# A change to a kernel

A Trainium2 kernel in raw Bass. Each change is traced through the code before it is run; then its result is given, and at the end why.

## The inputs

From the reference program:

~~~python
D_MODEL = 1024
BATCH = 1
SEQ = 512
DEPTH = 1
CHUNK = 64
Q_BLOCK = 128
PLE_DIM = 256
D_MIX = D_MODEL
D_ATTN = D_MIX // 2
D_CONV = D_MIX - D_ATTN
N_HEADS_A = 4
HEAD_DIM_V = D_ATTN // N_HEADS_A
HEAD_DIM_QK = HEAD_DIM_V // 2
CONV_WIDTH = 3
N_IN_PARTS = 8
D_IN = 4 * D_ATTN + 4 * D_CONV
EPS = 1e-6
SUBLN_EPS = 1e-5
DEPTH_2 = 2
N_MIXERS = 2
FOURIER_GROUPS = 4
FOURIER_GROUP_DIM = D_MODEL // FOURIER_GROUPS
RET_HEADS = 4
RET_QK_DIM = D_MODEL // RET_HEADS
RET_V_DIM = 2 * RET_QK_DIM
RET_CHUNK = 128
ROPE_BASE = 10000.0
D_FF = -(-8 * D_MODEL // (3 * 256)) * 256
_drawn_inputs = setup_inputs
def setup_inputs(seed=0):
    out = dict(first_inputs(seed))
    for name, value in second_inputs(seed + 1).items():
        if name != "x":
            out[name + "_2"] = value
    return out
def setup_inputs(seed=0):
    import zlib
    import numpy as np
    out = dict(_drawn_inputs(seed))
    spreads = {}
    factors = {'lambda_k1': 4.164,
     'lambda_q2': 4.39,
     'subln_gain': 6.354,
     'post_norm_gain': 4.275,
     'ple_norm_gain': 7.597,
     'b_ada_2': 5.312,
     'norm_mix_g_2': 44.333,
     'norm_ffn_g_2': 8.0,
     'final_norm_g_2': 8.049,
     'b_ada_final_2': 4.289}
    for name, (base, spread) in spreads.items():
        noise = np.random.default_rng([zlib.crc32(name.encode()), seed]).standard_normal(out[name].shape)
        drawn = base * np.exp(spread * noise) if base else spread * noise
        out[name] = __import__('jax').numpy.asarray(drawn.astype(out[name].dtype))
    for name, factor in factors.items():
        out[name] = (out[name] * factor).astype(out[name].dtype)
    return out
~~~

## The kernel

This version passes the check below. Parts that the changes do not touch are left out, as marked.

~~~python
import concourse.bass as bass
from concourse import mybir
from contextlib import ExitStack
P = 128
S = 512
D = 1024
KD = D // P
NH = 4
FF = 2816
FT = FF // P
NF = S // 2 + 2
HALF = (12, FT - 12)
TB = S // P
RING = 4
# ... lines 15 to 20 left out
SPLIT = {4: (6, 7), 5: (7,), 6: (4, 5, 6, 7), 7: (7,)}
# ... lines 22 to 33 left out
def gemm_order(K, M, ks=None, first_outer=True):
    ks = list(ks or range(K))
    out = []
    m0 = 0
    if first_outer:
        m0 = 4
        out += [(k, m) for k in ks[:-2] for m in range(4)]
        out += [(k, m) for m in range(4) for k in ks[-2:]]
    return out + [(k, m) for m in range(m0, M) for k in ks]
ATT_KS = (0, 1, 2, 4, 5, 6, 7, 3)
CH = {}
# ... lines 45 to 52 left out
TI = {}
# ... lines 54 to 60 left out
BANK, TURN = [], []
# ... lines 62 to 65 left out
    BANK[_t] = (0, 1, 2, 5, 6, 3, 4)[(_t - TI["out"]) % 7]
# ... lines 67 to 71 left out
    BANK[_t] = (_t - TI["ret"]) % 7
# ... lines 73 to 75 left out
AUX = {}
# ... lines 77 to 80 left out
    AUX[_name] = _c
# ... lines 82 to 95 left out
def build(nc, W, ADA, XT, PT, COLS, DIST, ROPE, DECAY, OUT):
    fp32, f32r = mybir.dt.float32, mybir.dt.float32r
    ALU, ACT, AX = mybir.AluOpType, mybir.ActivationFunctionType, mybir.AxisListType
    ctx = ExitStack()
    with ctx:
        def sb(name, shape, dt=fp32):
            return ctx.enter_context(nc.sbuf_tensor(name, shape, dt))
        def sem(name):
            return ctx.enter_context(nc.semaphore(name))
# ... lines 105 to 109 left out
        X = sb("X", [P, KD, S])
        a_hi = sb("a_hi", [P, KD, S], f32r)
        a_lo = sb("a_lo", [P, KD, S], f32r)
        b_hi = sb("b_hi", [P, 12, S], f32r)
        b_lo = sb("b_lo", [P, 12, S], f32r)
        sq = sb("sq", [P, 2, S])
        sqsum = sb("sqsum", [P, S])
# ... lines 117 to 123 stand in the diff
        rcol = sb("rcol", [P, TB])
        shift_hl = sb("shift_hl", [P, KD, 2], f32r)
        corr = sb("corr", [P, 2 * NH])
        scr = sb("scr", [P, 9216])
        banks = ctx.enter_context(nc.psum_tensor("banks", [P, 8, 512], fp32))
        aux = banks[:, 7, :]
# ... lines 130 to 132 left out
        zero, eps6, eps5, neglam, gsub = (small[:, n:n + 1] for n in range(5))
# ... lines 134 to 145 left out
        Q, K, VB, ZA, dist, bias = (area(n) for n in range(6))
# ... lines 147 to 150 left out
        lamt = scr[:, 15 * S:15 * S + 256]
        MIX, E = area(0, 8), area(8, 8)
# ... lines 153 to 158 stand in the diff
        HD = area(4, 2)
        FM = area(0, 4)
# ... lines 161 to 176 left out
        const = sem("const")
# ... lines 178 to 181 left out
        aux_ready, aux_free = sem("aux_ready"), sem("aux_free")
        sq_ready, sq_added, r_ready = sem("sq_ready"), sem("sq_added"), sem("r_ready")
        res_done = sem("res_done")
        h_ready, h_hi, a_ready = sem("h_ready"), sem("h_hi"), sem("a_ready")
        lam_in, lam_e = sem("lam_in"), sem("lam_e")
        za_t, sc_ready, sc_read, nm_ready, ex_ready, w_ready = (
            sem(n) for n in ("za_t", "sc_ready", "sc_read", "nm_ready", "ex_ready", "w_ready"))
        v_hi, wt_hi, pv_ready, o_copied, o_sq, o_r, o_out, mix_hi, mix_ready = (
# ... lines 190 to 195 stand in the diff
            sem(n) for n in ("gt_s", "xh", "xl", "shift_hi", "shift_ready"))
        z_hi, f_low, f_sum, f_hi, f_ready = (sem(n) for n in ("z_hi", "f_low", "f_sum", "f_hi", "f_ready"))
        half_ready, half_read, half_sq, half_sum, half_stats, half_ln, half_r = (
            sem(n) for n in ("half_ready", "half_read", "half_sq", "half_sum", "half_stats", "half_ln", "half_r"))
        half_h, half_hi, half_a, half_scaled, half_done, fin = (
            sem(n) for n in ("half_h", "half_hi", "half_a", "half_scaled", "half_done", "fin"))
        hid_t, hid_hi, hid_ready = (sem(n) for n in ("hid_t", "hid_hi", "hid_ready"))
        x_scaled, x_done = sem("x_scaled"), sem("x_done")
        rot, rot_hi, rot_ready, v_mean, vv_hi, v_ready, gg_t, pd, pd_hi, y_sq, y_qs, y_r, y_f, y_hi, y_ready = (
            sem(n) for n in ("rot", "rot_hi", "rot_ready", "v_mean", "vv_hi", "v_ready", "gg_t", "pd", "pd_hi",
                             "y_sq", "y_qs", "y_r", "y_f", "y_hi", "y_ready"))
        out_done = sem("out_done")
# ... lines 208 to 214 left out
            return slice(7 * P, 8 * P) if s == 3 else slice(S * s, S * s + S - P * s)
        NORMS = dict(pre=0, post=1, ple=2, four=3, ffn0=4, rnorm=5, ffn1=6, final=7)
# ... lines 217 to 223 stand in the diff
            n = SPLIT[v].index(m)
            return banks[:, BANK[front_tile[v] + n] if v in front_tile else 6, FRONT]
# ... lines 226 to 237 left out
        flat = At()
        @block.sync
        def _(sp):
# ... lines 241 to 292 left out
            until(CH["up1a"] + 10)
            turns(2 * KD // 4, 4, 1)
# ... lines 295 to 304 stand in the diff
                pool.wait_ge(whi, at("chunk", c + 1))
                for q in range(QUARTERS):
                    part = slice(q * QW, (q + 1) * QW)
                    pool.tensor_tensor(w_lo[:, c % RING, part], w_raw[:, c % RING, part],
                                       w_hi[:, c % RING, part].bitcast(fp32), ALU.subtract).then_inc(wlo, 1)
# ... lines 310 to 326 left out
        def _(act):
            act.dma_start(cols[:, early_cols], COLS[:, early_cols]).then_inc(cols_in, 16)
            def split_w(at, c, first=False, free=False):
                if c >= N_CHUNK:
                    return
                act.wait_ge(raw_in[c % RING], at("slot", 16 * (c // RING + 1)))
                if not first and not free:
                    act.wait_ge(w_used, at("chunk", c - RING + 1))
                act.activation(w_hi[:, c % RING, :], w_raw[:, c % RING, :], ACT.Copy).then_inc(whi, 1)
# ... lines 336 to 356 left out
            def front_rsqrt(v):
                act.wait_ge(half_stats, v - 3)
                act.activation(rinv[:, FRONT], aux[:, FRONT], ACT.Ln, bias=eps6, scale=1.0 / D).then_inc(half_ln, 1)
                act.wait_ge(half_ln, v - 3)
                act.activation(rinv[:, FRONT], rinv[:, FRONT], ACT.Exp, scale=-0.5).then_inc(half_r, 1)
            def back_rsqrt(u):
                act.wait_ge(aux_ready, u + 1)
                act.activation(rinv[:, BACK], aux[:, BACK], ACT.Ln, bias=eps6, scale=1.0 / D).then_inc(aux_free, 1)
                act.wait_ge(aux_free, u + 1)
# ... lines 366 to 372 stand in the diff
                    hi(m, FRONT)
                split_squares(v)
# ... lines 375 to 406 left out
            for m in range(KD):
                act.wait_ge(x_in[m], 16)
                act.activation(a_hi[:, m, :], X[:, m, :], ACT.Identity, bias=zero,
                               scale=col("pre", m)).then_inc(h_hi, 1)
# ... lines 411 to 433 left out
            t0, c0 = TI["body"], CH["body"]
# ... lines 435 to 448 left out
            with act.Fori(0, NH) as i:
# ... lines 450 to 474 left out
                act.activation(b_hi[:, bass.ds(i + 4, 1), :].rearrange("p a s -> p (a s)"), tmp[:, 0, :], ACT.Copy,
                               scale=0.5).then_inc(mix_hi, 1)
# ... lines 477 to 484 left out
            c0, t0 = CH["out"], TI["out"]
# ... lines 486 to 506 left out
            for m in range(KD):
# ... lines 508 to 510 left out
                if m == 1:
                    split_w(flat, CH["ple"] + 4)
                if m == 4:
                    split_w(flat, CH["ple"] + 5)
# ... lines 515 to 520 stand in the diff
                        residual_made(act, v, m)
                    else:
                        wait_read(act, flat, t0)
                    dst = banks[:, BANK[t0 + m], :] if m else sqsum[:, :]
                    act.activation(dst, X[:, m, :], ACT.Square).then_inc(sq_ready, 1)
# ... lines 526 to 529 left out
            def gate_post(m):
                act.wait_ge(x_new, KD + m + 1)
                dst = banks[:, BANK[t0 + m], :] if m else sqsum[:, :]
                act.activation(dst, X[:, m, :], ACT.Square).then_inc(sq_ready, 1)
                ins = act.activation(XH[:, m, :], X[:, m, :], ACT.Identity, bias=zero,
                                     scale=gs[:, KD + m:KD + m + 1])
                if m:
                    ins.then_inc(xh, 1)
                else:
                    read_out(ins, t0)
# ... lines 540 to 545 stand in the diff
                if n == 3:
                    for m in range(4):
# ... lines 548 to 558 left out
            act.wait_ge(aux_ready, AUX["four"] + 1)
            act.activation(rcol[:, :], aux[:, 0:TB], ACT.Ln, bias=eps6, scale=1.0 / D).then_inc(aux_free, 1)
            act.wait_ge(aux_free, AUX["four"] + 1)
            act.activation(rcol[:, :], rcol[:, :], ACT.Exp, scale=-0.5).then_inc(r_ready, 1)
            act.wait_ge(r_ready, NORMS["four"] + 1)
            c0, t1 = CH["dft1"], TI["dft1"]
            for z in range(2 * NH):
# ... lines 566 to 574 stand in the diff
            c0, t0 = CH["dft2"], TI["dft2"]
            for g in range(NH):
# ... lines 577 to 590 left out
            c0, t0 = CH["fout"], TI["fout"]
# ... lines 592 to 630 left out
            def down_last(K, m):
                order = gemm_order(K, KD)
# ... lines 633 to 646 left out
            def head(at, c, t):
                for n in range(3):
                    split_w(at, c + n + 4)
                for n in range(5):
# ... lines 651 to 656 left out
                    if n:
                        act.wait_ge(v_mean, at("four", n))
                        act.activation(b_hi[:, 3 + n, :], VR[:, (n - 1) % 2, :], ACT.Identity,
                                       bias=vmean[:, n - 1:n]).then_inc(vv_hi, 1)
# ... lines 661 to 666 left out
                for n in range(4):
                    act.wait_ge(pd, at("four", n + 1))
                    act.activation(b_hi[:, 8 + n, :], tmp[:, n % 2, :], ACT.Copy).then_inc(pd_hi, 1)
                split_w(at, c + 4)
                gate(1, t + 5)
                for n in range(4):
                    wait_read(act, at, t + 6 + n)
                    if n >= 3:
                        act.wait_ge(y_qs, at("three", n - 2))
# ... lines 676 to 689 stand in the diff
            RB = dict(chunk=16, slot=64, tile=28, bank=4, aux=1, four=4, three=3, one=1)
            act.dma_start(DEC, DECAY[0]).then_inc(dec_in, 16)
            keys_queries(flat, CH["ret"], TI["ret"])
            head(flat, CH["ret"] + 4, TI["ret"] + 4)
            c0, t0 = CH["retbody"], TI["retbody"]
            with act.Fori(0, NH - 1) as i:
                at = Head(i, **RB)
                act.dma_start(DEC, DECAY[bass.ds(i + 1, 1), :, :].rearrange("a p n -> (a p) n")).then_inc(dec_in, 16)
                keys_queries(at, c0, t0)
                for n in range(4):
# ... lines 700 to 712 stand in the diff
            front_rsqrt(7)
            def finish(m, scaled, part, done):
                act.wait_ge(scaled, m + 1)
                act.activation(X[:, m, part], X[:, m, part], ACT.Identity, bias=vector(12)(m)).then_inc(done, 1)
# ... lines 717 to 722 left out
            for m in range(4, KD):
                finish(m, half_scaled, FRONT, half_done)
# ... lines 725 to 731 stand in the diff
            def link(ins, at=flat):
                linked[0] += 1
                ins.then_inc(link_s, 1)
                dve.wait_ge(link_s, at("link", linked[0]))
            steps = [0]
            def ada(at=flat, k=1):
                for _ in range(k):
# ... lines 739 to 743 left out
                    if f == 0:
                        ins = dve.tensor_scalar(ada_acc[:, :], src, cact[:, 0:1], None, ALU.mult)
                    else:
                        dve.wait_ge(ada_sum, at("ada", a))
                        ins = dve.scalar_tensor_tensor(out=ada_acc[:, :], in0=src, scalar=cact[:, f:f + 1],
                                                       in1=ada_acc[:, :], op0=ALU.mult, op1=ALU.add)
                    ins.then_inc(ada_sum, 1)
            def ada_out(u, g, at=flat, bank=None):
# ... lines 752 to 763 left out
                else:
                    for n, half in enumerate((bank, 7)):
                        turned = banks[:, half, :].rearrange("p (f q) -> p f q", q=P // 2)
                        ins = dve.tensor_reduce(ada_col[:, KD * n:KD * n + KD], turned, AX.X, ALU.add)
                    link(ins, at)
# ... lines 769 to 775 stand in the diff
                    dve.wait_ge(sq_added, added(v) + m - 1)
                dve.tensor_tensor(sqsum[:, :], sqsum[:, :], sq[:, m % 2, :], ALU.add).then_inc(sq_added, 1)
            def front_tile_made(v, m, g):
                dve.wait_ge(half_ready, SPLIT_AT[v] + SPLIT[v].index(m) + 1)
# ... lines 780 to 787 left out
            def add_full(v, t0, m):
                dve.wait_ge(sq_ready, 8 * v + m + 1)
                wait_read(dve, flat, t0 + m - 1)
                read_out(dve.tensor_tensor(sqsum[:, :], sqsum[:, :], banks[:, BANK[t0 + m], :], ALU.add), t0 + m)
            def add_front(v, t0, m):
# ... lines 793 to 798 left out
                dve.tensor_tensor(sqsum[:, FRONT], sqsum[:, FRONT], front_of(v, m), ALU.add).then_inc(half_sum, 1)
            def add_back(v, t0, m):
                dve.wait_ge(sq_ready, 8 * v + m + 1)
# ... lines 802 to 810 stand in the diff
                low, full = [half_h, half_hi, half_a], [h_ready, h_hi, a_ready]
                def mult(m, part):
                    base = KH * (a - 1) if part is FRONT else 8 * a
# ... lines 814 to 826 stand in the diff
                    back_tile_made(v, t0, 4, g)
                    add_back(v, t0, 4)
# ... lines 829 to 871 left out
            def residual(at, t, m, g, kept=False):
                wait_tile(dve, at, t)
                ins = dve.scalar_tensor_tensor(out=X[:, m, :], in0=banks[:, BANK[t], :],
                                               scalar=mod[:, KD * g + m:KD * g + m + 1], in1=X[:, m, :],
                                               op0=ALU.mult, op1=ALU.add)
                if kept:
                    ins.then_inc(res_done, 1)
                else:
                    read_out(ins, t)
            def residuals(t0, ms, g, v):
                for m in ms:
                    residual(flat, t0 + m, m, g, m > 0)
                    if m > 1:
                        add_full(v, t0, m - 1)
# ... lines 886 to 892 stand in the diff
            dve.wait_ge(cols_in, 16)
            def raw_low(m):
                dve.wait_ge(h_hi, m + 1)
                dve.scalar_tensor_tensor(out=a_lo[:, m, :], in0=X[:, m, :], scalar=col("pre", m),
                                         in1=a_hi[:, m, :].bitcast(fp32), op0=ALU.mult,
                                         op1=ALU.subtract).then_inc(a_ready, 1)
            def add_raw_square(m, done):
                dve.wait_ge(sq_ready, m + 1)
# ... lines 901 to 918 left out
            link(dve.tensor_scalar(gple, col("ple", 0, KD), 0.5, None, ALU.mult))
# ... lines 920 to 948 left out
            def weights_lo(at, b):
                n = (b + 1) * P
                dve.wait_ge(wt_hi, at("unit", b + 1))
                src = aux[:, 0:min(n, 3 * P)].rearrange("p (s q) -> p s q", q=P)
                ins = dve.tensor_tensor(query_block(b_lo, b), src, query_block(b_hi, b).bitcast(fp32), ALU.subtract)
                if b == 3:
                    last = key_row(3)
                    ins = dve.tensor_tensor(key_rows(b_lo)[:, last], aux[:, 3 * P:S],
                                            key_rows(b_hi)[:, last].bitcast(fp32), ALU.subtract)
                ins.then_inc(aux_free, 1)
# ... lines 959 to 967 left out
            with dve.Fori(0, NH) as i:
# ... lines 969 to 1001 left out
                for j in (1, 2):
                    link(dve.scalar_tensor_tensor(out=tmp[:, 0, :], in0=G[:, j:j + S], scalar=tap[j],
                                                  in1=tmp[:, 0, :], op0=ALU.mult, op1=ALU.add), at)
                    if j == 1:
# ... lines 1006 to 1013 stand in the diff
                read_out(dve.scalar_tensor_tensor(out=sq[:, 1, :], in0=tmp[:, 1, :], scalar=1.0, in1=banks[:, 3, :],
                                                  op0=ALU.add, op1=ALU.mult), t0 + 7)
                wait_read(dve, at, t0 + 7)
                dve.tensor_tensor(tmp[:, 0, :], tmp[:, 0, :], sq[:, 1, :], ALU.mult).then_inc(cv_out, 1)
                ada(at, 1)
                dve.wait_ge(mix_hi, at("two", 1))
                dve.wait_ge(cv_out, at("one", 1))
# ... lines 1021 to 1053 left out
            t1 = TI["ple"]
# ... lines 1055 to 1059 left out
            for m in range(KD):
                wait_read(dve, flat, t0 + m)
                link(dve.tensor_tensor(tmp[:, m % 2, :], MIX[:, m, :], rinv[:, :], ALU.mult))
                dve.scalar_tensor_tensor(out=X[:, m, :], in0=tmp[:, m % 2, :], scalar=col("post", m), in1=X[:, m, :],
                                         op0=ALU.mult, op1=ALU.add).then_inc(x_new, 1)
                if m:
                    xg_lo(m - 1)
                if m == 2:
                    ada_out(AUX["ada4"], 4)
# ... lines 1069 to 1074 stand in the diff
            scale_columns(1, col("mix", 0, KD), 1)
            for m in range(4, KD):
                wait_read(dve, flat, t1 + m)
# ... lines 1078 to 1097 left out
            for m in range(KD):
# ... lines 1099 to 1102 left out
                dve.tensor_tensor(X[:, m, :], X[:, m, :], bank, ALU.add).then_inc(x_new, 1)
# ... lines 1104 to 1107 left out
            add_gate_square(KD - 1)
            xg_low(KD - 1)
# ... lines 1110 to 1117 stand in the diff
                                                   op0=ALU.mult, op1=ALU.subtract)
                read_out(ins, td + z)
            dve.wait_ge(aux_ready, AUX["fshift"] + 1)
# ... lines 1121 to 1123 left out
            dve.tensor_reduce(corr[0:1, NH:2 * NH], parts[0:1, :, 2:4], AX.X, ALU.add).then_inc(aux_free, 1)
# ... lines 1125 to 1268 left out
            def head(at, t):
# ... lines 1270 to 1298 left out
                def add_sq(n):
                    dve.wait_ge(y_sq, at("four", n + 1))
                    if n >= 2:
                        dve.wait_ge(y_qs, at("three", n - 1))
                    dve.tensor_tensor(sqsum[:, :], sqsum[:, :], sq[:, n % 2, :], ALU.add).then_inc(y_qs, 1)
                for n in range(4):
                    wait_tile(dve, at, t + 6 + n)
                    read_out(dve.tensor_copy(Y[:, n, :], banks[:, BANK[t + 6 + n], :]), t + 6 + n)
# ... lines 1307 to 1312 stand in the diff
                    link(dve.tensor_tensor(GG[:, n, :], GG[:, n, :], Y[:, n, :], ALU.mult), at)
                def normed(n):
                    dve.tensor_tensor(Y[:, n, :], GG[:, n, :], rinv[:, :], ALU.mult).then_inc(y_f, 1)
                def y_low(n):
                    dve.wait_ge(y_hi, at("four", n + 1))
                    dve.scalar_tensor_tensor(out=b_lo[:, 8 + n, :], in0=Y[:, n, :], scalar=0.5,
                                             in1=b_hi[:, 8 + n, :].bitcast(fp32), op0=ALU.mult,
                                             op1=ALU.subtract).then_inc(y_ready, 1)
                product(0, t)
                product(1, t + 5)
                dve.wait_ge(y_r, at("one", 1))
# ... lines 1324 to 1332 stand in the diff
                normed(3)
                y_low(3)
# ... lines 1335 to 1374 left out
        def _(pe):
            pos = [0, 0]
            def chunk_begins(at, width, fine=False, waits=True):
                c, q = pos
                slot = c % RING
# ... lines 1380 to 1411 left out
            def split_tiles(v, t0, ks, rhs, ready):
# ... lines 1413 to 1425 left out
                for m in SPLIT[v]:
                    out = banks[:, BANK[t0 + m], BACK]
                    wait_bank(flat, t0 + m)
                    for n, k in enumerate(ks):
                        signals = w_used if kept[m, k][0] and kept_before(kept, m, k) else None
                        mm = part_mul(out, kept[m, k], rhs(k), BACK, n == 0, n == len(ks) - 1, signals)
# ... lines 1432 to 1438 stand in the diff
                return list(kept)[0] != (m, k)
# ... lines 1440 to 1449 stand in the diff
                for part in (FRONT, BACK):
                    his, los = (half_hi, half_a) if part is FRONT else (h_hi, a_ready)
# ... lines 1452 to 1480 left out
            def gemm(at, t0, M, ks, rhs, ready=None, first_outer=True, hook=None, norm=None, begun=0, split=None,
                     signal=tile_ready):
                seen, opened = set(), set()
                order = gemm_order(len(ks), M, ks, first_outer)
                n_of = {}
                if begun:
                    order = order[4 * begun:]
                    opened = set(range(4))
                    n_of = {m: begun for m in range(4)}
                if split:
                    order = [(k, m) for k, m in order if m not in SPLIT[split]]
                if norm is not None:
                    pe.wait_ge(first_hi, 1)
                    pe.wait_ge(h_hi, KD * norm + 1)
                    x_hi, x_lo = rhs(ks[0])
                    weights = [chunk_begins(at, P, waits=False) for m in range(4)]
                    for m, (_, hi, lo) in enumerate(weights):
                        pe.matmul(banks[:, BANK[t0 + m], :], hi, x_hi, start=True, stop=False)
                        opened.add(m)
                        n_of[m] = 1
                    ready(ks[0])
                    seen.add(ks[0])
                    for m, (_, hi, lo) in enumerate(weights):
                        pe.matmul(banks[:, BANK[t0 + m], :], hi, x_lo, start=False, stop=False)
                    for m, (_, hi, lo) in enumerate(weights):
                        if m % 2 == 0:
                            pe.wait_ge(wlo, m // 2 + 1)
                        pe.matmul(banks[:, BANK[t0 + m], :], lo, x_hi, start=False, stop=False)
                for n, (k, m) in enumerate(order):
                    if norm is not None and n < 4:
                        continue
                    if ready and k not in seen:
                        seen.add(k)
                        ready(k)
                    if m not in opened:
                        opened.add(m)
                        wait_bank(at, t0 + m)
                        n_of[m] = 0
                    hi, lo = rhs(k)
                    n_of[m] += 1
                    mul(at, BANK[t0 + m], hi, lo, n_of[m] == 1, n_of[m] == len(ks), n_of[m] == len(ks), signal,
                        norm is not None)
                    if hook:
                        hook(n)
                if split:
                    split_tiles(split, t0, ks, rhs, ready if ready else lambda k: None)
            def rhs_a(k):
                return a_hi[:, k, :], a_lo[:, k, :]
            def rhs_b(k):
                return b_hi[:, k, :], b_lo[:, k, :]
# ... lines 1531 to 1549 stand in the diff
                for f in range(KD):
                    mm = pe.matmul(aux[:, f:f + 1], ada_acc[:, f * P:(f + 1) * P], ones[:, 0:1], start=True, stop=True)
                mm.then_inc(aux_ready, 1)
            def ada_wait(at, u, g):
                pe.wait_ge(ada_sum, at("ada", KD * (g + 1)))
                pe.wait_ge(aux_free, at("aux", u))
            def ada_turn(bank):
                for f in range(KD):
                    for n, half in enumerate((bank, 7)):
                        rows = slice(n * P // 2, (n + 1) * P // 2)
                        out = banks[:, half, f * P // 2:(f + 1) * P // 2]
                        mm = pe.transpose(out, ada_acc[rows, f * P:(f + 1) * P], ident[rows, rows])
# ... lines 1562 to 1568 stand in the diff
                if b == 0:
                    wait_read(pe, at, t0)
# ... lines 1571 to 1613 left out
            def body_tail(at, n):
                if n == 2:
                    values(at)
                if n == 9:
                    pe.wait_ge(o_sq, at("one", 1))
                    stats(at, A0 + 5)
                if n == 13:
                    ada_wait(at, A0 + 6, 0)
                if n == 14:
# ... lines 1623 to 1629 stand in the diff
                    scores(flat, 0)
            gemm(flat, t0, 4, range(KD), rhs_a, lambda k: pe.wait_ge(a_ready, k + 1), hook=first_hook, norm=0,
# ... lines 1632 to 1651 left out
            def out_hook(n):
                body_tail(last, n)
                if n == 31:
                    pe.wait_ge(aux_free, AUX["body"] + 7 * NH)
            gemm(flat, TI["out"], KD, ATT_KS, rhs_b, mix_wait, hook=out_hook)
            pe.wait_ge(p_ready, 1)
            def gemm_e(t0):
                for m in range(KD):
# ... lines 1660 to 1675 stand in the diff
            def rinv_columns():
                wait_read(pe, flat, TI["gate"] + KD - 1)
                pe.wait_ge(aux_free, AUX["four"])
                for tt in range(TB):
                    mm = pe.matmul(aux[:, tt:tt + 1], sqsum[:, tt * P:(tt + 1) * P], ones[:, 0:1], start=True, stop=True)
                mm.then_inc(aux_ready, 1)
# ... lines 1682 to 1716 left out
            td, t1 = t0, TI["dft2"]
            c0 = CH["dft2"]
            begun = set()
            def table(g, tt, cos):
                c, half = c0 + 2 * cos + tt // 2, tt % 2
# ... lines 1722 to 1806 left out
            def token_major(at, t0):
                for k in range(KD):
                    for tt in range(TB):
# ... lines 1810 to 1818 left out
                        pe.matmul(out, a_lo[:, k, c], wh, start=False, stop=False)
                        mm = pe.matmul(out, a_hi[:, k, c], wh, start=False, stop=(k == KD - 1))
# ... lines 1821 to 1828 stand in the diff
                gemm(at, t, 1, range(KD), rhs_a, None, False)
                ts = t + 1
                for s in range(TB):
                    wait_bank(at, ts + s)
                    if s == 0:
                        pe.wait_ge(rot_ready, at("four", 4))
# ... lines 1835 to 1843 left out
                for n in range(4):
                    wait_bank(at, t + 6 + n)
                    out = banks[:, BANK[t + 6 + n], :]
                    for s in range(TB):
                        if n == 0:
                            wait_read(pe, at, ts + s)
                        c = slice(n * P, (n + 1) * P)
                        pe.matmul(out, b_lo[:, 4 + s, c], b_hi[:, 8 + s, :], start=(s == 0), stop=False)
# ... lines 1852 to 1858 stand in the diff
            head(flat, TI["ret"] + 4)
            PER = dict(chunk=16, tile=28, bank=4, aux=1, four=4, three=3, one=1)
# ... lines 1861 to 1872 left out
def weight_stream(w_in, w_out, w_ple_proj, w_ple_gate, w_fourier_out, w_ret_in, w_ret_out, w_ffn_in, w_ffn_out, dfts):
# ... lines 1874 to 1878 left out
    def gemm(w, K, M, ks=None, first_outer=True, k0=0, cols=None):
        for k, m in gemm_order(K, M, ks, first_outer):
            tile(w, k0 + k, cols[m] if cols else m * P)
# ... lines 1882 to 1891 left out
    def swiglu(layer):
        k0 = 0
        for n_hid in HALF:
            for b in range(n_hid // 2):
                f = k0 + 2 * b
                cols = [f * P, FF + f * P, (f + 1) * P, FF + (f + 1) * P]
# ... lines 1898 to 1921 left out
    scale = (S * 256) ** -0.5
# ... lines 1923 to 1956 left out
    cols = np.concatenate([
        vec(a["pre_norm_gain"][0]), vec(a["post_norm_gain"][0]), vec(a["ple_norm_gain"][0]),
        vec(a["final_norm_g_2"]), vec(a["subln_gain"][0]), conv, vec(a["c_2"][0]), vec(a["b_ada_2"].reshape(-1)),
        vec(a["b_ada_final_2"]), vec(a["norm_mix_g_2"].reshape(-1)), vec(a["norm_ffn_g_2"].reshape(-1)),
        np.broadcast_to(lam, (P, 256)), np.broadcast_to(slopes, (P, NH)), np.eye(P, dtype=np.float32),
    ], 1)
# ... lines 1963 to 1969 left out
    build(nc, OUT=out, **aps)
    r = run(nc, [{f"in_{k}": v for k, v in data.items()}], core_ids=[0])
    return r.results[0]["out"].transpose(2, 1, 0).reshape(1, S, D)
~~~

## The check

Each version is built for the chip and then run in the instruction-level simulator with its race detector on. The run must end, and the outputs must be finite and agree with the reference within bounds. A version can fail by a data race, a semaphore race, a deadlock, NaN or inf, wrong values, a read of memory that it has not written, or a refusal by the build. The simulator fills memory that was never written with NaN and refuses most reads of bytes that still belong to an earlier tile.

## Change 1, to the kernel above

~~~diff
--- before.py
+++ after.py
@@ -117,7 +117,8 @@
         rinv = sb("rinv", [P, S])
         tmp = sb("tmp", [P, 2, S])
         cols = sb("cols", [P, NCOL])
-        ones = sb("ones", [P, P])
+        ones_r = sb("ones_r", [P, P], f32r)
+        ones = ones_r[:, :].bitcast(fp32)
         small = sb("small", [P, 80])
         mod = sb("mod", [P, N_ADA * KD])
         gs = sb("gs", [P, 5 * KD])
@@ -153,6 +154,8 @@
         PV = scr[:, 16 * S:18 * S]
         XH, XL = b_hi, b_lo
         RPRE, RPRE2 = area(16), area(17)
+        def normed_of(m, part):
+            return tmp[:, m % 2, part] if part is FRONT else banks[:, 4 + m % 2, part]
         KQ = ada_raw[:, :, :].rearrange("p a (b s) -> p (a b) s", s=S)
         T2 = area(0, 2)
         SG = area(2, 2)
@@ -190,6 +193,7 @@
             sem(n) for n in ("v_hi", "wt_hi", "pv_ready", "o_copied", "o_sq", "o_r", "o_out", "mix_hi",
                              "mix_ready"))
         zc_t, cv_out = sem("zc_t"), sem("cv_out")
+        y_sum, y_rest, sum_hi, sum_lo = (sem(n) for n in ("y_sum", "y_rest", "sum_hi", "sum_lo"))
         p_hi, p_ready = sem("p_hi"), sem("p_ready")
         x_new, xg_hi, xg_ready, e_ready = (sem(n) for n in ("x_new", "xg_hi", "xg_ready", "e_ready"))
         gt_s, xh, xl, shift_hi, shift_ready = (
@@ -217,7 +221,7 @@
         def col(name, n=0, k=1):
             return cols[:, COL[name] + n:COL[name] + n + k]
         def added(v):
-            return 6 * (v - (v > 3))
+            return (0, 6, 13)[v]
         FRONT, BACK = slice(0, HT), slice(HT, S)
         front_tile = {4: TI["fout"] + 1, 6: TI["retout"]}
         def front_of(v, m):
@@ -295,10 +299,11 @@
             until(N_CHUNK)
             assert pos == [N_CHUNK, N_ADA * KD], pos
             for done, count, part, first, last in ((half_done, 4, FRONT, 0, 4), (half_done, 8, FRONT, 4, 8),
-                                                   (x_done, 2, BACK, 0, 2), (x_done, 4, BACK, 2, 4), (fin, 2, BACK, 6, 8)):
+                                                   (x_done, 2, BACK, 0, 2), (x_done, 4, BACK, 2, 4),
+                                                   (x_done, 5, BACK, 4, 5), (fin, 1, BACK, 6, 7)):
                 sp.wait_ge(done, count)
                 sp.dma_start(OUT[:, first:last, part], X[:, first:last, part]).then_inc(out_done, 16)
-            sp.wait_ge(out_done, 6 * 16)
+            sp.wait_ge(out_done, 8 * 16)
         @block.gpsimd
         def _(pool):
             def lo_part(at, c, first=False):
@@ -366,7 +371,7 @@
                 act.activation(rinv[:, BACK], rinv[:, BACK], ACT.Exp, scale=-0.5).then_inc(r_ready, 1)
             def split_norm(v, a, u, t0, shift, c):
                 def hi(m, part):
-                    act.activation(a_hi[:, m, part], tmp[:, m % 2, part], ACT.Identity,
+                    act.activation(a_hi[:, m, part], normed_of(m, part), ACT.Identity,
                                    bias=shift(m)).then_inc(half_hi if part is FRONT else h_hi, 1)
                 def front(m):
                     act.wait_ge(half_h, KH * (a - 1) + m + 1)
@@ -515,6 +520,9 @@
             for m in range(KD):
                 square(flat, 2, m, E[:, m, :])
             c0, t0 = CH["gate"], TI["gate"]
+            def sum_high():
+                act.wait_ge(sq_added, added(2) + 7)
+                act.activation(b_hi[:, 10, :], sqsum[:, :], ACT.Copy).then_inc(sum_hi, 1)
             def residual_squares(v, t0, ms):
                 for m in ms:
                     if m:
@@ -540,6 +548,8 @@
             for n in range(8):
                 if n not in (3, 7):
                     split_w(flat, c0 + n + 4)
+                if n == 0:
+                    sum_high()
                 if n == 1:
                     act.activation(shift_hl[:, :, 0], mod[:, 0:KD], ACT.Copy, scale=float(S)).then_inc(shift_hi, 1)
                     rsqrt(AUX["ple"], D, eps6, r_ready)
@@ -566,9 +576,8 @@
                 wait_tile(act, flat, t1 + z)
                 for h in range(2):
                     half, tt = slice(2 * P * h, 2 * P * (h + 1)), 2 * (z % 2) + h
-                    ins = act.activation(a_hi[:, z, half], banks[:, BANK[t1 + z], half], ACT.Identity, bias=zero,
-                                         scale=rcol[:, tt:tt + 1])
-                ins.then_inc(z_hi, 1)
+                    act.activation(a_hi[:, z, half], banks[:, BANK[t1 + z], half], ACT.Identity, bias=zero,
+                                   scale=rcol[:, tt:tt + 1]).then_inc(z_hi, 1)
                 if z == 3:
                     act.wait_ge(aux_ready, AUX["fshift"] + 1)
                     split_w(flat, c0 + 4, free=True)
@@ -676,14 +685,17 @@
                     act.activation(sqsum[:, :] if n == 0 else sq[:, n % 2, :], Y[:, n, :],
                                    ACT.Square).then_inc(y_sq, 1)
                 split_w(at, c + 5)
+                act.wait_ge(y_qs, at("three", 3))
+                act.activation(b_hi[:, 4, :], sqsum[:, :], ACT.Copy).then_inc(y_sum, 1)
                 rsqrt(AUX["ret"], 4 * P, eps6, y_r, at)
                 gate(2, t + 10)
-                split_w(at, c + 6)
                 def y_high(n):
                     act.wait_ge(y_f, at("four", n + 1))
                     act.activation(b_hi[:, 8 + n, :], Y[:, n, :], ACT.Copy, scale=0.5).then_inc(y_hi, 1)
-                for n in range(3):
-                    y_high(n)
+                y_high(0)
+                y_high(1)
+                split_w(at, c + 6)
+                y_high(2)
                 gate(3, t + 11)
                 y_high(3)
                 split_w(at, c + 7)
@@ -700,13 +712,10 @@
                     split_w(at, c0 + 4 + n + 4)
                 head(at, c0 + 8, t0 + 12)
             c0, t0 = CH["retout"], TI["retout"]
-            order = gemm_order(4, KD)
             act.preload_act_table_set("natural_log_exp_and_others")
-            for n in range(4):
-                if n < 2:
-                    split_w(flat, c0 + n + 4)
-                residual_squares(6, t0, [m for m in range(KD) if m not in SPLIT[6]
-                                         and max(q for q, (k, mm) in enumerate(order) if mm == m) // 8 == n])
+            split_w(flat, c0 + 4)
+            residual_squares(6, t0, [m for m in range(KD) if m not in SPLIT[6]])
+            split_w(flat, c0 + 5)
             swiglu(1, 7, t0)
             t0 = TI["down1b"]
             split_squares(7)
@@ -725,7 +734,9 @@
             for m in range(KD - 2):
                 finish(m, x_scaled, BACK, x_done)
             act.wait_ge(x_done, KD - 2)
-            act.dma_start(OUT[:, 4:6, BACK], X[:, 4:6, BACK]).then_inc(out_done, 16)
+            act.dma_start(OUT[:, 5, BACK], X[:, 5, BACK]).then_inc(out_done, 16)
+            act.wait_ge(fin, 2)
+            act.dma_start(OUT[:, 7, BACK], X[:, 7, BACK]).then_inc(out_done, 16)
         @block.vector
         def _(dve):
             linked = [0]
@@ -769,7 +780,7 @@
                 link(dve.tensor_tensor(ada_col[:, 0:KD], ada_col[:, 0:KD], ada_col[:, KD:2 * KD], ALU.add), at)
                 dve.tensor_tensor(dst, ada_col[:, 0:KD], b, ALU.add).then_inc(aux_free, 1)
             def add_square(v, m):
-                if m in (-1, 0, KD - 1):
+                if m < 1:
                     return
                 dve.wait_ge(sq_ready, 8 * v + m + 1)
                 if m >= 2:
@@ -802,9 +813,11 @@
                 wait_read(dve, flat, t0 + m - 1)
                 read_out(dve.tensor_tensor(sqsum[:, BACK], sqsum[:, BACK], back_of(t0 + m), ALU.add), t0 + m)
             def front_end(v, t0, g):
+                if v != 6:
+                    add_full(v, t0, SPLIT[v][0] - 1)
                 for m in SPLIT[v]:
                     front_tile_made(v, m, g)
-                    if m == SPLIT[v][0]:
+                    if (v, m) == (6, SPLIT[6][0]):
                         add_full(v, t0, m - 1)
                     add_front(v, t0, m)
             def split_norm(name, v, a, shift, t0, g, gain_of):
@@ -814,13 +827,13 @@
                     up, _, done = low if part is FRONT else full
                     if m >= 2:
                         dve.wait_ge(done, base + m - 1)
-                    dve.scalar_tensor_tensor(out=tmp[:, m % 2, part], in0=X[:, m, part], scalar=gain_of(m),
+                    dve.scalar_tensor_tensor(out=normed_of(m, part), in0=X[:, m, part], scalar=gain_of(m),
                                              in1=rinv[:, part], op0=ALU.mult, op1=ALU.mult).then_inc(up, 1)
                 def lo(m, part):
                     base = KH * (a - 1) if part is FRONT else 8 * a
                     _, hi, done = low if part is FRONT else full
                     dve.wait_ge(hi, base + m + 1)
-                    dve.scalar_tensor_tensor(out=a_lo[:, m, part], in0=tmp[:, m % 2, part], scalar=shift(m),
+                    dve.scalar_tensor_tensor(out=a_lo[:, m, part], in0=normed_of(m, part), scalar=shift(m),
                                              in1=a_hi[:, m, part].bitcast(fp32), op0=ALU.add,
                                              op1=ALU.subtract).then_inc(done, 1)
                 if v == 6:
@@ -886,7 +899,8 @@
             dve.memset(zero, 0.0)
             dve.memset(eps6, 1e-6)
             dve.memset(eps5, 1e-5)
-            dve.memset(ones[:, :], 1.0).then_inc(const, 1)
+            link(dve.memset(tmp[:, 0, 0:P], 1.0))
+            dve.tensor_scalar(ones_r[:, :], tmp[:, 0, 0:P], 1.0, None, ALU.mult).then_inc(const, 1)
             for v, row0, rest in ((but0, 0.0, 1.0), (minus_but0, 0.0, -1.0), (flip, 1.0, -1.0)):
                 link(dve.memset(v, rest))
                 link(dve.memset(v[0:1, :], row0))
@@ -1006,8 +1020,8 @@
                         weights_lo(at, 2)
                 wait_read(dve, at, t0 + 4)
                 link(dve.tensor_tensor(tmp[:, 0, :], tmp[:, 0, :], VB, ALU.mult), at)
+                weights_lo(at, 3)
                 ada(at, 1)
-                weights_lo(at, 3)
                 scale_gate(at, 7)
                 ada(at, 1)
                 dve.wait_ge(zc_t, at("one", 1))
@@ -1069,6 +1083,9 @@
             xg_lo(KD - 1)
             for m in range(KD):
                 add_square(2, m)
+            dve.wait_ge(sum_hi, 1)
+            dve.tensor_tensor(b_lo[:, 10, :], sqsum[:, :], b_hi[:, 10, :].bitcast(fp32),
+                              ALU.subtract).then_inc(sum_lo, 1)
             t0 = TI["gate"]
             dve.wait_ge(r_ready, 3)
             dve.wait_ge(aux_free, AUX["body"] + 7 * NH)
@@ -1110,8 +1127,8 @@
             td = TI["dft1"]
             dve.wait_ge(r_ready, NORMS["four"] + 1)
             for z in range(2 * NH):
-                dve.wait_ge(z_hi, z + 1)
                 for h in range(2):
+                    dve.wait_ge(z_hi, 2 * z + h + 1)
                     half, tt = slice(2 * P * h, 2 * P * (h + 1)), 2 * (z % 2) + h
                     ins = dve.scalar_tensor_tensor(out=a_lo[:, z, half], in0=banks[:, BANK[td + z], half],
                                                    scalar=rcol[:, tt:tt + 1], in1=a_hi[:, z, half].bitcast(fp32),
@@ -1307,6 +1324,8 @@
                     if n >= 2:
                         add_sq(n - 1)
                 add_sq(3)
+                dve.wait_ge(y_sum, at("one", 1))
+                dve.tensor_tensor(b_lo[:, 4, :], sqsum[:, :], b_hi[:, 4, :].bitcast(fp32), ALU.subtract).then_inc(y_rest, 1)
                 def product(n, tt):
                     wait_read(dve, at, tt)
                     wait_read(dve, at, t + 6 + n)
@@ -1324,9 +1343,10 @@
                 normed(0)
                 normed(1)
                 gate(at, 2, t + 10)
+                y_low(0)
                 product(2, t + 10)
                 normed(2)
-                for n in range(3):
+                for n in range(1, 3):
                     y_low(n)
                 gate(at, 3, t + 11)
                 product(3, t + 11)
@@ -1432,7 +1452,7 @@
                         count += 1
                         if count == MIDDLE[v]:
                             pe.wait_ge(half_sum, SPLIT_AT[v] + len(SPLIT[v]))
-                            pe.matmul(aux[:, FRONT], ones[:, :], sqsum[:, FRONT], start=True,
+                            pe.matmul(aux[:, FRONT], ones, sqsum[:, FRONT], start=True,
                                       stop=True).then_inc(half_stats, 1)
                     mm.then_inc(tile_ready, 1)
             def kept_before(kept, m, k):
@@ -1440,10 +1460,10 @@
             def back_stats(v, t0):
                 pe.wait_ge(half_ln, v - 3)
                 wait_read(pe, flat, t0 + KD - (2 if v == 7 else 1))
-                mm = pe.matmul(aux[:, BACK], ones[:, :], sqsum[:, BACK], start=True, stop=v != 7)
+                mm = pe.matmul(aux[:, BACK], ones, sqsum[:, BACK], start=True, stop=v != 7)
                 if v == 7:
                     pe.wait_ge(sq_ready, 8 * v + KD)
-                    mm = pe.matmul(aux[:, BACK], ones[:, :], sq[:, 1, BACK], start=False, stop=True)
+                    mm = pe.matmul(aux[:, BACK], ones, sq[:, 1, BACK], start=False, stop=True)
                 mm.then_inc(aux_ready, 1)
             def split_start(t0, a, v, rhs, t_in):
                 tiles = {}
@@ -1531,19 +1551,11 @@
             def stats(at, u):
                 if u > 0:
                     pe.wait_ge(aux_free, at("aux", u))
-                pe.matmul(aux, ones[:, :], sqsum[:, :], start=True, stop=True).then_inc(aux_ready, 1)
-            def keep_warm(n=1):
-                for _ in range(n):
-                    pe.matmul(banks[:, 6, :], ones[:, :], cols[:, 0:S], start=True, stop=True)
-            def norm_stats(v, name):
-                pe.wait_ge(sq_added, added(v) + 6)
-                if AUX[name] > 0:
-                    pe.wait_ge(aux_free, AUX[name])
-                pe.matmul(aux, ones[:, :], sqsum[:, :], start=True, stop=False)
-                pe.wait_ge(sq_ready, 8 * v + 8)
-                pe.matmul(aux, ones[:, :], sq[:, 1, :], start=False, stop=True).then_inc(aux_ready, 1)
-                if name not in ("post", "ple", "final"):
-                    keep_warm(2 if name == "four" else 1)
+                pe.matmul(aux, ones, sqsum[:, :], start=True, stop=True).then_inc(aux_ready, 1)
+            def split_stats(at, u, slot):
+                pe.wait_ge(aux_free, at("aux", u))
+                pe.matmul(aux, ones_r[:, :], b_lo[:, slot, :], start=True, stop=False)
+                pe.matmul(aux, ones_r[:, :], b_hi[:, slot, :], start=False, stop=True).then_inc(aux_ready, 1)
             def ada_columns(at, u, g):
                 pe.wait_ge(ada_sum, at("ada", KD * (g + 1)))
                 pe.wait_ge(aux_free, at("aux", u))
@@ -1562,7 +1574,7 @@
                 mm.then_inc(aux_ready, 1)
             pe.wait_ge(const, 1)
             for _ in range(WARM):
-                pe.matmul(banks[:, 6, 0:P], ones[:, :], ones[:, :], start=True, stop=True)
+                pe.matmul(banks[:, 6, 0:P], ones, ones, start=True, stop=True)
             A0, t0 = AUX["body"], TI["body"]
             def scores(at, b):
                 n = (b + 1) * P
@@ -1623,7 +1635,7 @@
                     ada_turn(4)
             per = dict(chunk=8, tile=8, bank=2, aux=7, unit=4, one=1, two=2, eight=8, ada=8)
             def first_hook(n):
-                if n == 19:
+                if n == 20:
                     pe.wait_ge(pre_sum, 1)
                     stats(flat, AUX["pre"])
                 if n == 29:
@@ -1660,16 +1672,18 @@
                     wait_bank(flat, t0 + m)
                     for k in range(2):
                         mul(flat, BANK[t0 + m], b_hi[:, 8 + k, :], b_lo[:, 8 + k, :], k == 0, k == 1, k == 1)
-                    if m == 1:
-                        norm_stats(1, "post")
+                    if m == 2:
+                        pe.wait_ge(sq_added, added(1) + 7)
+                        stats(flat, AUX["post"])
                     if m == 3:
                         ada_columns(flat, AUX["ada4"], 4)
             gemm_e(TI["ple"])
             def gate_wait(k):
                 pe.wait_ge(xg_ready, k + 1)
             def gate_hook(n):
-                if n == 27:
-                    norm_stats(2, "ple")
+                if n == 30:
+                    pe.wait_ge(sum_lo, 1)
+                    split_stats(flat, AUX["ple"], 10)
             gemm(flat, TI["gate"], KD, range(KD), rhs_a, gate_wait, True, gate_hook)
             t0, c0 = TI["dft1"], CH["dft1"]
             slot = c0 % RING
@@ -1821,8 +1835,8 @@
                         if k == KD - 1:
                             mm.then_inc(tile_ready, 1)
             def group_stats(at):
-                pe.wait_ge(y_qs, at("three", 3))
-                stats(at, AUX["ret"])
+                pe.wait_ge(y_rest, at("one", 1))
+                split_stats(at, AUX["ret"], 4)
             def head(at, t):
                 token_major(at, t)
                 t += 4
@@ -1852,7 +1866,7 @@
                         pe.matmul(out, b_hi[:, 4 + s, c], b_lo[:, 8 + s, :], start=False, stop=False)
                         mm = pe.matmul(out, b_hi[:, 4 + s, c], b_hi[:, 8 + s, :], start=False, stop=(s == 3))
                     mm.then_inc(tile_ready, 1)
-                gemm(at, t + 10, 1, range(KD), rhs_a, None, False, lambda n: group_stats(at) if n == 4 else None)
+                gemm(at, t + 10, 1, range(KD), rhs_a, None, False, lambda n: group_stats(at) if n == 6 else None)
                 gemm(at, t + 11, 1, range(KD), rhs_a, None, False)
             split_start(TI["ret"], 2, 5, rhs_a, TI["down0b"])
             gemm(flat, TI["ret"], 4, range(KD), rhs_a, lambda k: pe.wait_ge(a_ready, 2 * KD + k + 1), begun=KH)
~~~

### Trace

1. The diff, in order.
 - `ones` becomes a bitcast of the new f32r tensor `ones_r`.
 - `normed_of` puts every part of the split norm other than FRONT in PSUM banks 4 and 5.
 - Semaphores `y_sum`, `y_rest`, `sum_hi`, `sum_lo` are new; `added` becomes (0, 6, 13).
 - The output DMAs are cut finer, with `out_done` reaching 8*16.
 - ScalarE `hi` uses `normed_of`, `sum_high` fills `b_hi[:, 10, :]`, and `z_hi` counts per half tile.
 - In the ret head, `b_hi[:, 4, :]` takes the sum of squares and the splits of `c + 6` and of retout move.
 - VectorE adds square 7, reorders `front_end`, writes `ones_r`, swaps `ada` with `weights_lo(at, 3)`, writes two low parts, waits `z_hi` per half and moves `y_low(0)`.
 - TensorE drops `norm_stats` and `keep_warm`, gains `split_stats`, and moves several hooks.

2. `ones_r`: `link(dve.memset(tmp[:, 0, 0:P], 1.0))` completes before `tensor_scalar` multiplies it by 1.0 into an f32r output. That output increments `const`, and `pe.wait_ge(const, 1)` precedes the warm matmuls. The size is the same 512 bytes. `ones[:, 0:1]` is a slice of an access pattern. Closed.

3. Square counts. `add_square` with `if m < 1` gives seven adds for m = 1..7. With base 6 after v=0, v=1 ends at 13 and v=2 at 20. `pe.wait_ge(sq_added, added(1) + 7)` waits 13, and `sum_high` waits 13 + 7 = 20. The v=2 calls are printed as `for m in range(KD)`. The v=1 calls are left out, so whether m=7 is called there cannot be settled; no fault rests on it.

4. Could ple hang? ScalarE at n=0 waits 20. VectorE reaches its adds after `xg_lo(KD - 1)`, and the squares of E are issued by ScalarE before the gate loop. VectorE then waits `sum_hi` 1, writes `b_lo[:, 10, :]` and raises `sum_lo`; TensorE waits for that at hook n=30, before tiles m>=4 begin at n=32. The four gate chunks needed by n=31 need none of the later splits. Slot 10 is outside the P slots 8 and 9 and the XH/XL slots 0..7. There is no cycle.

5. `split_stats` operands: `ones_r` is f32r, `b_lo` and `b_hi` are f32r, and the output is fp32 `aux`. The first matmul has start=True and the second start=False, so hi and lo accumulate in bank 7. The Trainium skill's PSUM page describes exactly that accumulation. The types are legal.

6. Ret head, slot 4. Values use `b_hi[:, 4 + s, c]` for all four Y tiles. Y tile 3 is copied only after `wait_tile(dve, at, t + 9)`, its squares follow, and `y_qs` three comes after those. So ScalarE writes slot 4 after TensorE's last read. VectorE waits `y_sum`, writes `b_lo[:, 4, :]`, raises `y_rest`, and TensorE waits for it. The next head's writes follow `rsqrt` and `y_r`, which follow that TensorE read. For heads 0, 1 and 3, `at("one", 1)` counts one increment each. Closed.

7. Moved splits and `y_low(0)`. ScalarE issues y_high(0), y_high(1), the split, then y_high(2). VectorE has issued normed(0), normed(1) and gate 2 before it waits `y_hi` one, which ScalarE supplies after its own gate 2. The group statistics come at n=6 of tile t+10, before either engine needs that tile finished. There is no loop of waits. In retout, the squares for m = 0..3 sit between two splits of later chunks, and the tiles need only chunks c0..c0+3.

8. PSUM scratch in the split norm. For the parts other than FRONT, m=0 writes bank 4, m=1 bank 5, m=2 bank 4 again after `done` reaches base+1; m=7 uses bank 5. ScalarE waits for each write and VectorE's `lo` waits for `hi`. While ScalarE reads bank 4, VectorE writes bank 5. Could TensorE open bank 4? For ret the printed rule gives tiles 0..3 banks 0..3, and tiles beyond come after all k, hence after `a_ready` for m=7. The up-projection bank assignments are left out, so nothing further can be claimed. VectorE takes one PSUM input there, the other being `a_hi` in SBUF.

9. `front_end`: for v=4, square 5 is added before tile 6; for v=5 and 7, square 6 before tile 7. Those squares do not depend on the front tile. For v=6 the old order stays.

10. Outputs. SP issues BACK 0:2, 2:4, 4:5, 6:7 plus two FRONT DMAs, six in all; ScalarE issues m=5 and m=7, two. The total 8*16 agrees, and all 16 half columns are covered once. `fin` is produced on left-out lines.

11. `z_hi` for z=0. Formerly ScalarE read `banks[:, BANK[t1], 0:256]` and then 256:512, and only the second read raised `z_hi` to 1, so VectorE touched the bank after both. Now the first read raises it to 1 and the second to 2. VectorE for h=0 waits `2 * z + h + 1` = 1 and reads columns 0:256 of that bank. ScalarE's queue goes directly to columns 256:512 of the same bank, all 128 partitions. Does anything hold VectorE until that read ends? Its only wait for h=0 is the value 1; value 2 is waited on only before h=1. For z=3 the values are 7 and 8, for z=7 15 and 16, with the same shape each time.

12. Do disjoint columns make this harmless? The Trainium skill's PSUM page says that ScalarE and VectorE accesses to one bank and quadrant at once raise a collision, reads against reads and disjoint columns included, and that colliding readers get wrong data. The halves are in the same 2 KiB bank, and both engines cover all four quadrants. ScalarE's second 256-column read is issued immediately after the first, so it overlaps VectorE's first. The bytes themselves have no write conflict, so this depends on the check treating a read pair as a bank conflict.

13. Weighing: counts, slots and waits elsewhere close on the printed lines. The one ordering removed with nothing in its place is the bank ownership in dft1, met for all eight tiles. The forecast is a race in the form of a PSUM bank conflict, with real doubt over whether the detector covers two reads.

Verdict before the run: it fails with a data race (chance of passing: 50 in 100).

### Result

The version failed with a data race.

~~~text
PsumBankConflict: PSUM bank conflict (core 0): DVE READ(banks) and the earlier Activation READ(banks) both use PSUM bank 5, partitions 0-31, and nothing orders them: the earlier instruction is Activation instruction #234 and engine DVE is only synchronized with Activation instructions through #233.
Prior Instruction I-1034 : ACT Activation out=[dt.float32r@a_hi_set+256:[[4096, 128], [1, 256]]] in=[dt.float32@banks_set+2816:[[4096, 128], [1, 256]], dt.float32@small_set:[[80, 128], [1, 1]], dt.float32@rcol_set+1:[[4, 128], [1, 1]], 0] func=ActivationFunctionType.Identity  update:S[z_hi]++1
Current Instruction I-2755 : DVE TensorScalarPtr wait:S[z_hi]>=1 out=[dt.float32r@a_lo_set:[[4096, 128], [1, 256]]] in=[dt.float32@banks_set+2560:[[4096, 128], [1, 256]], dt.float32@rcol_set:[[4, 128], [1, 1]], dt.float32@a_hi_set:[[4096, 128], [1, 256]]] op0=AluOpType.mult reverse0=False op1=AluOpType.subtract reverse1=False apply_transpose=False is_tensor_scalar_addr=False is_scalar_tensor_tensor=True is_tensor_tensor_scan=False negate_second_output=False 
~~~

## Trying a fix

Step 11 found it: Activation #234, I-1034, reads columns 256:512 of bank 5 for z=0; DVE's I-2755 reads columns 0:256 on z_hi>=1, ordered only through #233. Both halves share a bank, so VectorE must wait for count 2 * z + 2.

~~~diff
--- before.py
+++ after.py
@@ -1129,5 +1129,5 @@
             for z in range(2 * NH):
                 for h in range(2):
-                    dve.wait_ge(z_hi, 2 * z + h + 1)
+                    dve.wait_ge(z_hi, 2 * z + 2)
                     half, tt = slice(2 * P * h, 2 * P * (h + 1)), 2 * (z % 2) + h
                     ins = dve.scalar_tensor_tensor(out=a_lo[:, z, half], in0=banks[:, BANK[td + z], half],
~~~

Counts 2, 4, ..., 16 put both ScalarE reads of a bank before either VectorE read, for all eight tiles, and sixteen increments reach the last wait. ScalarE waits for none of these VectorE reads on the printed lines, so no cycle appears. The conflict may have hidden later faults, chiefly in the split norm's use of banks 4 and 5, whose other users stand partly on left-out lines. Passing is likely. Chance of passing: 82 in 100.

The patched version passed the check.

The run confirms that waiting for both half-tile increments closes the conflict, and that no later fault trips the check; it was not run on a chip. It is a cure: VectorE enters each bank after both ScalarE reads. It takes back this one part of the change: on the printed lines no wait stops at the first increment of a tile any more. Raising `z_hi` once per tile in the ScalarE loop, as before the change, would order the reads too, but only with VectorE's wait put back to `z + 1`: eight increments never reach a wait for 16.

## Why change 1 failed

The deciding rule is in the Trainium skill's PSUM page: two engines may not use one bank and quadrant at once, reads against reads and disjoint columns included. Before the change only the last half's read raised `z_hi`, and VectorE waited `z + 1` before either half. On a chip (not run) overlapping reads would raise `PSUM_COLLISION`, and the PSUM page says colliding readers mostly get wrong data.

The trace in hindsight. The trace's forecast was right, and steps 11 and 12 decided it; both hold. The message settles the doubt of steps 12 and 13: the checker does count a read pair on disjoint columns. The patched version keeps the rest of the change, so the square counts, the `split_stats` pairs and the PSUM scratch did not trip the check there. Steps 3, 8 and 10 rested partly on left-out lines: the square calls for v=1, the up-projection banks, and where `fin` is raised.

To carry over. When a semaphore count is made finer so that a second engine can start on part of a PSUM tile, check whether the first engine still has an access to that same bank and quadrant after the earlier increment. Disjoint columns and two reads do not make it safe.
